# A change to a kernel

A Trainium2 kernel in raw Bass. Each change is traced through the code before it is run; then its result is given, and at the end why.

## The inputs

From the reference program:

~~~python
D_MODEL = 1024
BATCH = 1
SEQ = 256
DEPTH = 1
BLOCK = 128
EPS = 1e-6
MLA_HEADS = 8
MLA_NOPE = 64
MLA_ROPE = 32
MLA_V = 64
MLA_KV_RANK = 256
ROPE_THETA = 10000.0
DIL_PATTERNS = ((128, 1), (512, 4), (2048, 16))
N_DIL_GROUPS = 3
DIL_HEADS = 8
DIL_HEAD_DIM = 64
N_EXPERT_GROUPS = 4
EXPERTS_PER_GROUP = 8
N_EXPERTS = N_EXPERT_GROUPS * EXPERTS_PER_GROUP
TOP_K_EXPERT = 2
D_FF_EXPERT = 256
MLA_Q_COLS = MLA_HEADS * (MLA_NOPE + MLA_ROPE)
DIL_COLS = 3 * N_DIL_GROUPS * DIL_HEADS * DIL_HEAD_DIM
GATE_COLS = 2 * D_MODEL
IN_COLS = MLA_Q_COLS + MLA_KV_RANK + MLA_ROPE + DIL_COLS + GATE_COLS
DEPTH_2 = 2
HEAD_DIM = 128
MOBA_HEADS = 4
RET_HEADS = 4
MOBA_BLOCK = 256
MOBA_TOPK = 3
MOBA_QCHUNK = 32
RET_CHUNK = 128
CONV_WIDTH = 3
PEER_HEADS = 8
PEER_NKEYS = 128
PEER_NEXPERTS = PEER_NKEYS * PEER_NKEYS
PEER_TOPK = 16
PEER_DKEY = 256
PEER_TOKCHUNK = 128
N_EVEN = (DEPTH_2 + 1) // 2
N_ODD = DEPTH_2 // 2
MOBA_W = MOBA_HEADS * HEAD_DIM
RET_W = RET_HEADS * HEAD_DIM
def setup_inputs(seed=0):
    out = dict(first_inputs(seed))
    for name, value in second_inputs(seed + 1).items():
        if name != "x":
            out[name + "_2"] = value
    return out
def setup_inputs(seed=0):
    import zlib
    import numpy as np
    out = dict(_drawn_inputs(seed))
    spreads = {}
    factors = {'b_gate': 8.0,
     'q_norm_mla': 5.386,
     'k_norm_mla': 4.509,
     'q_norm_dil': 8.0,
     'b_router_group': 24.736,
     'b_router_expert': 3.621,
     'norm_ffn_2': 5.43,
     'final_norm_2': 8.004}
    for name, (base, spread) in spreads.items():
        noise = np.random.default_rng([zlib.crc32(name.encode()), seed]).standard_normal(out[name].shape)
        drawn = base * np.exp(spread * noise) if base else spread * noise
        out[name] = jnp.asarray(drawn.astype(out[name].dtype))
    for name, factor in factors.items():
        out[name] = (out[name] * factor).astype(out[name].dtype)
    return out
~~~

## The kernel

This version passes the check below. Parts that the changes do not touch are left out, as marked.

~~~python
from contextlib import ExitStack
import numpy as np
import concourse.bass as bass
from concourse import mybir
P = 128
F32 = mybir.dt.float32
I32 = mybir.dt.int32
U32 = mybir.dt.uint32
ALU = mybir.AluOpType
ACT = mybir.ActivationFunctionType
X = mybir.AxisListType.X
EPS = 1e-6
# ... lines 13 to 15 left out
NSLOT = 6
# ... lines 17 to 23 left out
NX = 13
NMORE = 10
NTILE = 16
# ... lines 27 to 30 left out
class Signal:
    def __init__(self, sem):
        self.sem, self.n, self.now, self.plan = sem, 0, {}, None
    def up(self, *names, by=1):
        self.n += by
        for name in names:
            self.now[name] = self.n
        return by
    def mark(self, name):
        self.now[name] = self.n
    def at(self, name):
        return self.now.get(name, 1) if self.plan is None else self.plan[name]
    def restart(self):
        self.plan, self.now, self.n = self.now, {}, 0
class Table:
# ... lines 46 to 49 left out
    def __getitem__(self, name):
        return self.now.get(name, self.missing) if self.plan is None else self.plan[name]
    def all_of(self, name):
        return (self.now if self.plan is None else self.plan).get(name, ())
# ... lines 54 to 66 left out
def build(nc, a, out):
    ctx = ExitStack()
    with ctx:
        def sb(name, shape, dt=F32):
            return ctx.enter_context(nc.sbuf_tensor(name, shape, dt))
# ... lines 72 to 79 left out
        landed = [signal(f"s_slot_landed{i}") for i in range(NSLOT + NX)]
# ... lines 81 to 85 left out
        slot_of, spent = table(0), table((pe.sem, 1))
# ... lines 87 to 100 left out
        def sm(*shape):
            n = int(np.prod(shape))
# ... lines 103 to 105 left out
            if len(shape) == 2:
                v = v.rearrange("p (a b) -> p a b", a=shape[0])
            if len(shape) == 3:
                v = v.rearrange("p (a b c) -> p a b c", a=shape[0], b=shape[1])
# ... lines 110 to 114 left out
        class Rings:
# ... lines 116 to 129 left out
                return b, before
            def drop(self, name):
                self.held.discard(bank_of[name])
            def next_slot(self, name, place=None):
                s = place
                if place is None:
                    s = self.slots[self.slot % len(self.slots)]
                    self.slot += 1
                before, self.tile[s] = self.tile[s], name
                slot_of[name] = s
                return s, before
            def rotate(self, slots):
                self.slot, self.slots = 0, slots
            def narrow(self, n):
                self.slot, self.slots = 0, range(n)
        bank_of = table(0)
        rings = Rings()
        mhalf = sm(64)
        norms = ("attn", "ffn", "mix0", "ffn20", "mix1", "ffn21", "fin")
        gain_of = {n: i % 2 for i, n in enumerate(norms)}
        gain_src = {"attn": a["norm_attn"][0], "ffn": a["norm_ffn"][0], "mix0": a["norm_mix_2"][0],
                    "ffn20": a["norm_ffn_2"][0], "mix1": a["norm_mix_2"][1], "ffn21": a["norm_ffn_2"][1],
                    "fin": a["final_norm_2"]}
        ssn = {n: sm(2) for n in norms}
        Pj = arena[:, 0:2 * 7712].rearrange("p (c n) -> p c n", c=2)
        off = 2 * 7712
        qd = arena[:, off:off + 3072].rearrange("p (j t) -> p j t", t=T)
        kd = arena[:, off + 3072:off + 6144].rearrange("p (j t) -> p j t", t=T)
        off += 6144
        Bm = arena[:, off:off + 3 * 128 + 3 * 256]
        off += 1152
        E_of = {"mla": [arena[:, off + 256 * i:off + 256 * (i + 1)] for i in range(4)],
                "dil": [arena[:, 0:768]] + [arena[:, off + 768 * i:off + 768 * (i + 1)] for i in range(3)]}
        off += 2304
        pt_at = off
        off += 1536
        kv_all = arena[:, off:off + 2048]
        kv = kv_all.rearrange("p (c n) -> p c n", c=2)
        kv4 = kv_all.rearrange("p (c h n) -> p c h n", c=2, h=8)
        assert off + 2048 <= AR
        kv_at = off
        PT_of = {"mla": [arena[:, pt_at + 256 * i:pt_at + 256 * (i + 1)] for i in range(4)],
                 "dil": [arena[:, at_ + 768 * i:at_ + 768 * (i + 1)] for at_ in (pt_at, kv_at) for i in range(2)]}
        RD_of = {"mla": arena[:, pt_at + 1024:pt_at + 1536], "dil": arena[:, kv_at + 1536:kv_at + 2048]}
        OT_of = {"mla": xn[:, 0, :].rearrange("p (k t) -> p k t", k=4),
                 "dil": xn[:, 1, :].rearrange("p (k t) -> p k t", k=4)}
        xflat = xn[:, :, :].rearrange("p c n -> p (c n)")
        K = xflat[:, 0:1536].rearrange("p (c h n) -> p c h n", c=2, h=8)
        ckT = xflat[:, 1536:2048].rearrange("p (k t) -> p k t", k=2)
        qT = qd[0:96, 0:8, :]
        kT = kd[0:96, 0:8, :]
        nckv = vecs[:, 0:256]
        scratch = gain[:, 0, :]
        rb = sm(36)
        rw = sm(8, 36)
        iota32, ids, iota128, ones, tri, tri32 = sm(36), sm(4), sm(P), sm(P), sm(P), sm(32)
        i32 = iota32[:, 0:32]
        posf, ang, kk_, sn, cs = sm(2), sm(2, 16), sm(2, 16), sm(2, 16), sm(2, 16)
        ssq = sm(2, 24)
        ssc = sm(2)
        mx = sm(4, 2)
        den = sm(16)
        rden = sm(8)
        rden64_of = {"mla": xn[:, 1, 0:512], "dil": scratch[:, 0:512]}
        ssd = sm(96)
        cw = sm(24)
        iota16 = sm(16)
        tops, hid = sm(2, 128), sm(2, 128)
        top3 = tops.rearrange("p c (h k) -> p c h k", h=8)
        hid3 = hid.rearrange("p c (h k) -> p c h k", h=8)
        gz = sm(4)
        def past(e, mark, *of):
            for s in of:
                if s.at(mark):
                    e.wait_ge(s.sem, s.at(mark))
        def chain(e, s):
            if s.n:
                e.wait_ge(s.sem, s.n)
        def load(e, name, src, place=None):
            s, before = rings.next_slot(name, place)
# ... lines 210 to 215 stand in the diff
            return kept_tile if s == NSLOT else arena[:, 2048 * (s - NSLOT):2048 * (s - NSLOT + 1)]
        def tile(e, name, n):
            s = slot_of[name]
            e.wait_ge(landed[s].sem, landed[s].at(name))
            return place_of(s) if n == 0 else place_of(s).rearrange("p (k c) -> p k c", k=n)
        def used(name):
            spent[name] = (pe.sem, pe.n)
        def parts(n, kn):
            per = min(max(1, 2048 // n), 4 if n == 512 else 8)
            return [(k, min(per, kn - k)) for k in range(0, kn, per)]
        def load_tiles(e, name, w, at_, c0, n, kn=8):
            for i, (k, m) in enumerate(parts(n, kn)):
                load(e, (name, c0, k), w[at_ + i])
        def product_part(e, name, c0, n, lhs, k, m, kn):
            if k == 0:
                for c in range(2):
                    rings.take((name, c0, c), hold=True)
            s = slot_of[(name, c0, k)]
            wt = ring[:, s, 0:m * n].rearrange("p (k c) -> p k c", k=m)
            e.wait_ge(landed[s].sem, landed[s].at((name, c0, k)))
            for c in range(2):
                b = bank_of[(name, c0, c)]
                before = bank_before[(name, c0, c)]
                if k == 0 and before is not None:
                    e.wait_ge(*emptied[before])
                for i in range(m):
                    r = e.matmul(banks[:, b, 0:n], lhs[:, k + i, c * P:(c + 1) * P], wt[:, i, :],
                                 start=(k + i == 0), stop=(k + i == kn - 1))
                r.then_inc(pe.sem, pe.up((name, c0, c)))
                if k + m == kn:
                    rings.drop((name, c0, c))
            used((name, c0, k))
        bank_before = table(None)
        take_plain = rings.take
        def take(name, hold=False):
            b, before = take_plain(name, hold)
            bank_before[name] = before
            return b, before
        rings.take = take
        def product(e, name, c0, n, lhs, kn=8):
            for k, m in parts(n, kn):
                product_part(e, name, c0, n, lhs, k, m, kn)
        def chunk_product(e, kind, c0, c, k):
            name, s = (kind, c0, c), slot_of[(kind, c0, k)]
            if k == 0:
                _, before = rings.take(name, hold=True)
                if before is not None:
                    e.wait_ge(*emptied[before])
            wt = ring[:, s, :].rearrange("p (k c) -> p k c", k=4)
            e.wait_ge(landed[s].sem, landed[s].at((kind, c0, k)))
            for i in range(4):
                r = e.matmul(banks[:, bank_of[name], :], hT[:, k + i, c * P:(c + 1) * P], wt[:, i, :],
                             start=(k + i == 0), stop=(k + i == 7))
            r.then_inc(pe.sem, pe.up(name))
            if c == 1:
                used((kind, c0, k))
            if k == 4:
                rings.drop(name)
        def turn(e, name, blocks):
            b, before = rings.take(name)
            if before is not None:
                e.wait_ge(*emptied[before])
            m = blocks[0].shape[1]
            for i, s in enumerate(blocks):
                r = e.transpose(banks[0:m, b, i * P:(i + 1) * P], s, ident[:, :])
            r.then_inc(pe.sem, pe.up(name))
        def pe_idle_work(e, name, n, cols):
            b, before = rings.take(("idle", name))
            if before is not None:
                e.wait_ge(*emptied[before])
            for _ in range(n):
                r = e.matmul(banks[:, b, 0:cols.shape[1]], cols[:, 0:P], cols, start=True, stop=True)
            r.then_inc(pe.sem, pe.up(("idle", name)))
            emptied[("idle", name)] = (pe.sem, pe.n)
        def act_unload(e, name, dst, src):
            e.wait_ge(pe.sem, pe.at(name))
            e.copy(dst, src).then_inc(ac.sem, ac.up(name))
            emptied[name] = (ac.sem, ac.n)
        def dve_unload(e, name, dst, src):
            e.wait_ge(pe.sem, pe.at(name))
            e.tensor_copy(dst, src).then_inc(ve.sem, ve.up(name))
# ... lines 297 to 299 left out
        def gain_fetch(e, n):
            g = fetched("gain_" + n)
            e.dma_start(gain[:, gain_of[n], :], row(gain_src[n], D)).then_inc(g.sem, g.up("all", by=16))
# ... lines 303 to 307 left out
        def pool_rsqrt(e, s, name):
            e.wait_ge(ve.sem, ve.at(name))
            e.tensor_tensor(s, s, mhalf[:, 0:s.shape[1]], ALU.pow).then_inc(po.sem, po.up(name))
# ... lines 311 to 324 left out
        def pe_turn_chunk(e, n, c, src):
            for k in (0, 4):
                if n != "m":
                    e.wait_ge(ve.sem, ve.at(("xn", n, c, P * k)))
                turn(e, ("hT", n, c, k), [src[:, (k + i) * P:(k + i + 1) * P] for i in range(4)])
# ... lines 330 to 336 left out
        def sp_residual(e, n, w):
            for c0 in (0, 512):
                for k in (0, 4):
                    load(e, ("res" + n, c0, k), w[c0 // 256 + k // 4])
        def pe_residual(e, n, lhs, second, mid0, mid1, ready):
            def half(c, c0):
                name = ("res" + n, c0, "c", c)
                b, before = rings.take(name, hold=True)
                if before is not None:
                    e.wait_ge(*emptied[before])
                for k in (0, 4):
                    s = slot_of[("res" + n, c0, k)]
                    wt = ring[:, s, :].rearrange("p (k c) -> p k c", k=4)
                    e.wait_ge(landed[s].sem, landed[s].at(("res" + n, c0, k)))
# ... lines 351 to 424 left out
        def pe_pairs(e, tag, jobs, among):
            E, PT = E_of[tag], PT_of[tag]
            n_ = len(jobs) // 2
            def scores(i):
# ... lines 429 to 431 left out
                for at_, (b, h, g, col) in enumerate(plan):
                    name, part = (tag, "s", i, b), jobs[2 * i + h]["parts"][g]
                    if b not in seen:
                        seen.add(b)
                        _, before = rings.take(name)
                        if before is not None:
                            e.wait_ge(*emptied[before])
                    r = e.matmul(banks[:, bank_of[name], col:col + part[2]], part[0], part[1], start=True, stop=True)
# ... lines 440 to 450 left out
            def values(i):
                c, k, m = jobs[2 * i]["c"], i % 4, blocks_of(jobs[2 * i])
                name = (tag, "o", c)
                if k == 0:
                    _, before = rings.take(name, hold=True)
                    if before is not None:
# ... lines 457 to 476 left out
        def dve_pairs(e, tag, jobs, among):
            E = E_of[tag]
            n_ = len(jobs) // 2
            def softmax(n):
# ... lines 481 to 484 left out
                for b, h, g, col in score_plan(jobs[n - n % 2], jobs[n - n % 2 + 1]):
                    if h == n % 2:
                        name, part = (tag, "s", n // 2, b), job["parts"][g]
                        e.wait_ge(pe.sem, pe.at(name))
                        e.scalar_tensor_tensor(E[i][:, at_:at_ + part[2]], part[3], part[4],
                                               banks[:, bank_of[name], col:col + part[2]],
                                               ALU.mult, ALU.add).then_inc(ve.sem, ve.up())
                        emptied[name] = (ve.sem, ve.n)
                        at_ += part[2]
# ... lines 494 to 571 left out
        def sp_fill_step(e, c0, half):
            if c0 >= 5664 and half == 0:
                lo = c0 - 5664
                load(e, ("bias", c0), row(b_gate[lo:lo + 512], 512))
            load(e, ("in", c0, 4 * half), w_in[IN_AT[c0] + half])
# ... lines 577 to 582 left out
        def dve_fill_step(e, c0, half):
            if half and c0 >= 5664:
# ... lines 585 to 591 left out
                spent[("bias", c0)] = (ve.sem, ve.n)
# ... lines 593 to 613 left out
        def sync_first(e):
            for c in range(2):
                g = fetched(f"x{c}")
                e.dma_start(x[:, c, :], a["x"][0][c * P:(c + 1) * P, :]).then_inc(g.sem, g.up("all", by=16))
            g = fetched("ident")
            e.dma_start(ident[:, :], a["c_ident"]).then_inc(g.sem, g.up("all", by=16))
# ... lines 620 to 633 left out
        def tensor_first(e):
# ... lines 635 to 691 left out
            for c in range(2):
                e.wait_ge(ve.sem, ve.at(("dil", "OT", c)))
                for c0 in (0, 512):
                    name, s = ("o_dil", c0, c), slot_of[("o_dil", c0, 0)]
                    _, before = rings.take(name)
                    if before is not None:
                        e.wait_ge(*emptied[before])
                    e.wait_ge(landed[s].sem, landed[s].at(("o_dil", c0, 0)))
# ... lines 700 to 708 left out
        def dve_headnorm(e, tag, v, ss, g, n):
            h = v.shape[1]
# ... lines 711 to 719 left out
        def dve_rope(e, v, c_, s_, half, tmp, name):
            h = v.shape[1]
# ... lines 722 to 851 left out
        def scalar_first(e):
# ... lines 853 to 858 left out
            for name, at, src in (("qn_dil", 448, "q_norm_dil"), ("kn_dil", 640, "k_norm_dil")):
                g = fetched(name)
                e.dma_start(vecs[:, at:at + 192],
                            row(a[src].rearrange("l g d -> (l g d)"), 192)).then_inc(g.sem, g.up("all", by=16))
# ... lines 863 to 934 left out
        def gpsimd_first(e):
# ... lines 936 to 940 left out
            def bring(name, dst, src):
                g = fetched(name)
                e.dma_start(dst, src).then_inc(g.sem, g.up("all", by=16))
# ... lines 944 to 1016 left out
        def sp_expert(e, n, h, part, second):
            name = ("x", n, h, part)
            s, before = rings.next_slot(name)
            if before is not None:
                e.wait_ge(*spent[before])
# ... lines 1022 to 1031 left out
            if n < NTILE:
                src = w_x[n + NTILE * h, part]
            elif isinstance(e, Counting):
                src = w_x[0, part]
            else:
                src = w_x[bass.ds(second[h], 1), part].rearrange("a p n -> (a p) n")
            e.dma_start(slot_tile(s), src).then_inc(landed[s].sem, landed[s].up(name, by=16))
        def sp_tiles(e, lo, hi):
            second = {}
            def fetch(n, parts_):
# ... lines 1042 to 1045 left out
                for part in parts_:
                    for h in range(2):
                        sp_expert(e, n, h, part, second.get(n))
# ... lines 1049 to 1053 left out
        def pe_tiles(e, lo, hi, came, also):
# ... lines 1055 to 1060 left out
            def weights(n, part, m):
                out_ = []
                for h in range(2):
                    s = slot_of[("x", n, h, part)]
                    e.wait_ge(landed[s].sem, landed[s].at(("x", n, h, part)))
                    out_.append(slot_tile(s).rearrange("p (k c) -> p k c", k=m))
                return out_
            def up(n):
                b, before = rings.take(("up", n), hold=True)
                e.wait_ge(ac.sem, ac.at(("gT", n, 0)))
                e.wait_ge(ve.sem, ve.at(("gT", n, 4)))
                if before is not None:
                    e.wait_ge(*emptied[before])
                for part in range(2):
                    wt = weights(n, part, 4)
                    for k in range(4):
                        for h in range(2):
                            r = e.matmul(banks[H * h:H * h + H, b, :], gT[:, n % 2, 4 * part + k, H * h:H * h + H],
                                         wt[h][:, k, :], start=(part == 0 and k == 0), stop=(part == 1 and k == 3))
                    r.then_inc(pe.sem, pe.up(("up", n)))
                    for h in range(2):
                        used(("x", n, h, part))
# ... lines 1083 to 1085 left out
            def down(n):
                e.wait_ge(ac.sem, ac.at(("heT", n)))
                wt = weights(n, 2, 2)
                for hf in range(2):
                    b, before = rings.take(("down", n, hf))
                    if before is not None:
# ... lines 1092 to 1116 left out
                    e.wait_ge(pe.sem, pe.at(("up", n - 2)))
                act_unload(e, ("gT", n, 0), gT[:, n % 2, 0:4, :], turned(("gT", n, 0), P, 4))
            def up(n):
                e.wait_ge(pe.sem, pe.at(("up", n)))
                if n - 2 >= lo:
                    e.wait_ge(pe.sem, pe.at(("heT", n - 2)))
                e.activation(he[:, n % 2, :], banks[:, bank_of[("up", n)], 0:256],
                             ACT.Silu).then_inc(ac.sem, ac.up(("silu", n)))
# ... lines 1125 to 1142 left out
                    e.wait_ge(pe.sem, pe.at(("up", n - 2)))
                dve_unload(e, ("gT", n, 4), gT[:, n % 2, 4:8, :], turned(("gT", n, 4), P, 4))
            def up(n):
                name = ("up", n)
                hv = he[:, n % 2, :]
                e.wait_ge(ac.sem, ac.at(("silu", n)))
                e.tensor_tensor(hv, hv, banks[:, bank_of[name], 256:512], ALU.mult).then_inc(ve.sem, ve.up(("he", n)))
                emptied[name] = (ve.sem, ve.n)
# ... lines 1151 to 1163 left out
        def pool_tiles(e, lo, hi, came, stored):
            def rows_in(n):
# ... lines 1166 to 1168 left out
                e.indirect_dma_start(xg[:, i, :], None, h_rows,
                                     bass.IndirectOffsetOnAxis(ap=tab_g[:, n:n + 1], axis=0), bounds_check=T - 1,
                                     oob_is_err=False).then_inc(came[i].sem, came[i].up(("xg", n), by=16))
# ... lines 1172 to 1176 left out
            for n in range(lo, hi):
# ... lines 1178 to 1182 left out
                e.indirect_dma_start(y_rows, bass.IndirectOffsetOnAxis(ap=tab_r[:, n:n + 1], axis=0), ys[:, i, :], None,
                                     bounds_check=2 * T - 1, oob_is_err=False).then_inc(
                                         stored[i].sem, stored[i].up(("ys", n), by=16))
# ... lines 1186 to 1199 left out
        def sync_moe(e):
# ... lines 1201 to 1206 left out
            over_branch(e, count_over(e), landed, lambda: sp_tiles(e, NTILE, NT))
            rings.narrow(NSLOT)
        def tensor_moe(e):
# ... lines 1210 to 1215 left out
            def router(e, c):
                b, before = rings.take(("lg", c), hold=True)
                if before is not None:
# ... lines 1219 to 1236 left out
            def bank(name):
                b, before = rings.take(name)
                if before is not None:
# ... lines 1240 to 1470 left out
        def scalar_moe(e):
            g = fetched("h_rows")
            def store_rows(e, c):
                e.wait_ge(ve.sem, ve.at(("xn", "ffn", c)))
                e.dma_start(h_rows[c * P:(c + 1) * P, :], xn[:, c, :]).then_inc(g.sem, g.up("all", by=16))
# ... lines 1476 to 1488 left out
            for c in range(2):
# ... lines 1490 to 1492 left out
                e.dma_start(yb[:, c], y_view[:, c]).then_inc(g.sem, g.up("all", by=16))
# ... lines 1494 to 1559 left out
        def sync_even(e):
            def bring(c, c0, k, place):
                load(e, even_tile(c, c0, k), w_e[c0 // 256 + k // 4], place)
            def bring_join(c, c0, k, place):
                load(e, join_tile(c, c0, k), w_e_out[c0 // 256 + k // 4], place)
# ... lines 1565 to 1585 left out
            load(e, ("wq", 0, 0), a["c_w_q"][0, 0], NSLOT + 3)
            load(e, ("wq", 0, 1), a["c_w_q"][0, 1], NSLOT + 4)
# ... lines 1588 to 1593 left out
        def pe_even_in(e, c, c0, k):
            name, t = ("even", c0, c), even_tile(c, c0, k)
            if k == 0:
                _, before = rings.take(name, hold=True)
                if before is not None:
# ... lines 1599 to 1611 left out
        def pe_moba_scores(e, c, g):
            w_ = P * (c + 1)
            b, before = rings.take(("ms", c, g))
            if before is not None:
# ... lines 1616 to 1627 left out
        def pe_moba_values(e, c, g):
            name = ("moba", "o", c)
            if g == 0:
                _, before = rings.take(name, hold=True)
                if before is not None:
# ... lines 1633 to 1643 left out
        def pe_ret_scores(e, c, g):
            w_ = P * (c + 1)
            b, before = rings.take(("rs", c, g))
            if before is not None:
# ... lines 1648 to 1655 left out
        def pe_ret_values(e, c):
            b, before = rings.take(("ro", c))
            if before is not None:
# ... lines 1659 to 1671 left out
        def pe_join(e, c, c0, k):
            name, t = ("joined", c, c0), join_tile(c, c0, k)
            if k == 0:
                _, before = rings.take(name, hold=True)
                if before is not None:
# ... lines 1677 to 1850 left out
        def scalar_even(e):
# ... lines 1852 to 1854 left out
            for name, dst, src in (("tab", tab, a["c_rope2"]), ("dec0", dec0, decay[:, :, 0:P]),
                                   ("dec1", dec1, decay[:, :, P:3 * P])):
                g = fetched(name)
                e.dma_start(dst, src).then_inc(g.sem, g.up("all", by=16))
# ... lines 1859 to 1861 left out
            e.dma_start(kt, a["c_keys"][0]).then_inc(g.sem, g.up("all", by=16))
            g = fetched("conv")
            e.dma_start(cw, a["c_conv"]).then_inc(g.sem, g.up("all", by=16))
# ... lines 1865 to 1922 left out
        w_q, w_odd, w_odd_out = a["c_w_q"], a["c_odd_w_in"], a["c_odd_w_out"]
        def on_dve(m):
            return m // SEG in (1, 2) and m % 4 == 3 or m >= LAST - 4 and m % 2 == 1
        OB = ((("cg", 0), ("hx", 0), ("bg", 0), ("cg", 1), ("hx", 1), ("bg", 1)),
              (("bg", 1), ("hx", 1), ("cg", 1), ("cg", 0), ("hx", 0), ("bg", 0)))
        part_at = {(c, *part): j for c in range(2) for j, part in enumerate(OB[c])}
# ... lines 1929 to 1932 left out
            return 1 if j == min(part_at[c, "cg", hf], part_at[c, "hx", hf]) else 2
        KEPT = {("hx", 1, 0): NSLOT, ("hx", 1, 4): 3, ("bg", 1, 0): 4, ("bg", 1, 4): 5}
        KEPT_Q = {3: 4, 4: 5, 5: NSLOT, 6: 3, 7: None}
        def odd_tile(c, j, k):
            part = (*OB[c][j], k)
            return ("odd", "both", *part) if part in KEPT else ("odd", c, j, k)
        def q_tile(c, h):
            return ("wq", 1, "both", h) if h in KEPT_Q else ("wq", 1, c, h)
        OCOL = {"bg": 0, "cg": 1024, "hx": 2048}
        beside = {}
        choices_at = {0: (0, 0, 1, 5)}
        def put(p, *what):
            beside.setdefault(p, []).append(what)
        def norm_steps(p, n, c):
            put(p, "square", n, c)
            put(p + 1, "mean", n, c)
            put(p + 2, "normed", n, c)
        def head_steps(p, c, h):
            for i in range(8):
                put(p + i, "q", c, h, i)
            put(p + 9, "sc", c, h)
        put(0, "out1", 1536)
        put(3, "out1", 2048)
        for i, c0 in enumerate((1024, 2560, 3072)):
            for k in (0, 4):
                put((4, 7, 10, 14, 17, 21)[2 * i + k // 4], "in1", c0, k)
        for i in range(6):
            put(6 + i, "rope1", i)
        for kind in range(4):
            put(24 + kind, "kind1", kind)
        for g in range(2):
            put(30 + g, "moba1", g)
            put(32 + g, "ret1", g)
            put(36 + g, "turn1", g)
            put(39 + g, "value1", g)
        put(41, "kept1")
        put(42, "joined1")
        put(43, "mean1")
        put(44, "gated1")
        put(46, "cat1")
        put(47, "side1", 0)
        put(48, "side1", 4)
        for i, (c0, k) in enumerate(((0, 0), (0, 4), (512, 0), (512, 4))):
            put((49, 53, 56, 60)[i], "join1", c0, k)
        put(62, "joined", 1)
        norm_steps(63, "ffn20", 1)
        put(67, "turn", "ffn20", 1)
        put(70, "gain", "ffn21", "ffn20")
        SCORES = [(9, 2, (0,)), (19, 3, (0,)), (35, 4, (0,)), (51, 5, (0,)), (70, 6, (0, 1)), (84, 7, (0, 1)),
                  (92, 0, (1,)), (100, 1, (1,)), (106, 2, (1,)), (110, 3, (1,)), (114, 4, (1,)), (118, 5, (1,))]
        for p, h, cs_ in SCORES:
            put(p, "scores", h, cs_)
        asked = [(0, (0,)), (1, (0,))] + [(h, cs_) for _, h, cs_ in SCORES]
        asked_before = {q: [r for r in asked[:i] if r[0] % 2 == q[0] % 2][-1:] for i, q in enumerate(asked)}
        asked_last = [[r for r in asked if r[0] % 2 == i][-1] for i in range(2)]
        choices_at[13] = (0, 0, 2, 4)
        for j in range(3, 16):
            choices_at[16 * (j - 2) + 8 + (2 if j == 6 else 0)] = (0, j // 8, j % 8, 3)
        put(SEG + 2, "keys")
        for c in range(2):
            base = SEG * (c + 1)
            norm_steps(base + 4, "mix1", c)
            put(base + 5, "edge", c)
            put(base + 7, "turn", "mix1", c)
            for j in range(6):
                for k in range(8):
                    put(base + 9 + 8 * j + k, "in", c, j, k)
            for hf, at_u, at_b in ((0, 26, 34), (1, 50, 58)) if c == 0 else ((1, 34, 42), (0, 50, 58)):
                put(base + at_u, "turn_u", c, hf)
                for k in range(4):
                    put(base + at_u + 2 + k, "conv", c, 4 * hf + k)
                put(base + at_b, "turn_b", c, hf)
            for hf in range(2):
                for k in range(8):
                    put(base + 60 + 8 * hf + k, "out", c, hf, k)
            norm_steps(base + 76, "ffn21", c)
            put(base + 79, "turn", "ffn21", c)
            for i, h in enumerate(HEADS[1, c]):
                late = 4 if (c, h) == (0, 3) else 0
                head_steps(base + (81, 91)[i] if i < 2 else base + SEG + 16 * (i - 2) - 2 + late, c, h)
# ... lines 2013 to 2018 stand in the diff
            load(e, ("wq", 0, 4), w_q[0, 4], 2)
            load(e, join_tile(1, 0, 0), w_e_out[0], 3)
            load(e, ("wq", 0, 5), w_q[0, 5], 4)
            load(e, join_tile(1, 0, 4), w_e_out[1], 5)
            load(e, join_tile(1, 512, 0), w_e_out[2], 3)
            load(e, join_tile(1, 512, 4), w_e_out[3], 5)
            load(e, ("wq", 0, 6), w_q[0, 6], 3)
            load(e, ("wq", 0, 7), w_q[0, 7], 5)
            for h in range(2):
                load(e, ("wq again", h), w_q[0, h], 5)
            e.wait_ge(ve.sem, ve.at(("joined", 1, 512)))
            for p in range(LAST):
                for what in beside.get(p, ()):
                    if what[0] == "in" and what[3] % 4 == 0:
                        _, c, j, k = what
                        part, hf = OB[c][j]
                        kept = KEPT.get((part, hf, k))
# ... lines 2036 to 2049 stand in the diff
            wt = tile(e, t, 8)
            if 1 in cs_:
                await_hT(e, "ffn20", 1)
            b, before = rings.take(("q", L, h, cs_))
            if before is not None:
                e.wait_ge(*emptied[before])
            for f in range(2):
                for k in range(8):
                    r = e.matmul(banks[:, b, f * T + lo:f * T + hi], wt[:, k, f * P:(f + 1) * P], hT[:, k, lo:hi],
                                 start=(k == 0), stop=(k == 7))
            r.then_inc(pe.sem, pe.up(("q", L, h, cs_)))
            used(t)
            b, before = rings.take(("sc", L, h, cs_))
            if before is not None:
                e.wait_ge(*emptied[before])
            g = fetched(f"kt{L}")
            e.wait_ge(g.sem, g.at("all"))
            e.wait_ge(ac.sem, ac.at(("q", L, h, cs_)))
            for c in cs_:
                for f in range(2):
                    r = e.matmul(banks[:, b, (2 * c + f) * P:(2 * c + f + 1) * P],
                                 qp[h % 2][:, f * T + c * P:f * T + (c + 1) * P], kt[:, 2 * h + f, :],
                                 start=True, stop=True)
            r.then_inc(pe.sem, pe.up(("sc", L, h, cs_)))
        def act_score(e, L, h, cs_):
            lo, hi = P * cs_[0], P * (cs_[-1] + 1)
            for h_, c_ in asked_before[h, cs_]:
                e.wait_ge(pe.sem, pe.at(("sc", L, h_, c_)))
            act_unload(e, ("q", L, h, cs_), qp[h % 2].rearrange("p (f t) -> p f t", f=2)[:, :, lo:hi],
                       banks[:, bank_of[("q", L, h, cs_)], :].rearrange("p (f t) -> p f t", f=2)[:, :, lo:hi])
            e.wait_ge(pe.sem, pe.at(("sc", L, h, cs_)))
            b = bank_of[("sc", L, h, cs_)]
            if 0 in cs_:
                if h >= 2:
                    e.wait_ge(ve.sem, ve.at(("scfree", L, 0, h - 2)))
                e.copy(sc0[h % 2], banks[:, b, 0:256]).then_inc(ac.sem, ac.up(("sc", L, 0, h)))
            if 1 in cs_:
                e.copy(sc1[h], banks[:, b, 256:512]).then_inc(ac.sem, ac.up(("sc", L, 1, h)))
            emptied[("sc", L, h, cs_)] = (ac.sem, ac.n)
        def head_before(c, h):
            if c:
                return ("sc", 1, 1, h + 2) if h < 6 else ("sc", 1, 0, h)
            return ("sc", 1, 0, h - 2) if h >= 2 else ("sc", 0, *asked_last[h])
        def pe_beside(e, what):
            kind = what[0]
            if kind == "in1":
                pe_even_in(e, 1, what[1], what[2])
            if kind == "kind1":
                pe_turn_kind(e, 1, what[1])
            if kind == "moba1":
                pe_moba_scores(e, 1, what[1])
            if kind == "ret1":
                pe_ret_scores(e, 1, what[1])
            if kind == "turn1":
                pe_moba_turn(e, 1, what[1])
            if kind == "value1":
                pe_moba_values(e, 1, what[1])
            if kind == "kept1":
                pe_ret_values(e, 1)
            if kind == "side1":
                pe_turn_cat(e, 1, what[1])
            if kind == "join1":
                pe_join(e, 1, what[1], what[2])
            if kind == "scores":
                pe_score(e, 0, what[1], what[2])
            if kind == "turn":
                _, n, c = what
                pe_turn_chunk(e, n, c, xn[:, c, :])
            if kind == "in":
                _, c, j, k = what
                name, w = ("O", c, j), odd_tile(c, j, k - k % 4)
                if k == 0:
                    _, before = rings.take(name, hold=True)
                    if before is not None:
                        e.wait_ge(*emptied[before])
                    await_hT(e, "mix1", c)
                wt = tile(e, w, 4)
                r = e.matmul(banks[:, bank_of[name], :], hT[:, k, c * P:(c + 1) * P], wt[:, k % 4, :],
                             start=(k == 0), stop=(k == 7))
                if k % 4 == 3:
# ... lines 2130 to 2141 left out
            if kind == "out":
                _, c, hf, k = what
                name, w = ("oddres", c, hf), ("oddout", c, hf, k - k % 4)
                if k == 0:
                    _, before = rings.take(name, hold=True)
                    if before is not None:
                        e.wait_ge(*emptied[before])
                    for part in range(2):
                        e.wait_ge(ve.sem, ve.at(("y", c, part)))
# ... lines 2151 to 2157 left out
            if kind == "q":
                _, c, h, i = what
                name = ("q", 1, c, h)
                if i == 0:
                    _, before = rings.take(name, hold=True)
                    if before is not None:
# ... lines 2164 to 2166 left out
                wt = tile(e, q_tile(c, h), 8)
# ... lines 2168 to 2171 left out
                if i == 7:
                    r.then_inc(pe.sem, pe.up(name))
                    used(q_tile(c, h))
                    rings.drop(name)
            if kind == "sc":
                _, c, h = what
                b, before = rings.take(("sc", 1, c, h))
                if before is not None:
# ... lines 2180 to 2186 left out
        def act_beside(e, what):
# ... lines 2188 to 2210 left out
            if kind == "keys":
                e.wait_ge(pe.sem, pe.at(("sc", 0, *asked[-1])))
                g = fetched("kt1")
                e.dma_start(kt, a["c_keys"][1]).then_inc(g.sem, g.up("all", by=16))
# ... lines 2215 to 2312 left out
        def dve_choose(e, L, c, h):
# ... lines 2314 to 2354 left out
            for s_, src, dst in ((0, pu_hi, e1), (1, pu_lo, e2)):
                chain(e, ve)
                step(e.tensor_copy(af, src))
# ... lines 2358 to 2387 left out
        def pe_position(e, p):
            for what in beside.get(p, ()):
# ... lines 2390 to 2395 left out
        def pe_value(e, m):
            L, c, h, k = SLOTS[m]
            first, last = m % SEG == 0, m == last_on_pe(m)
            if first:
                for hf in range(2):
                    _, before = rings.take(("acc", L, c, hf), hold=True)
                    if before is not None:
# ... lines 2403 to 2411 left out
        def dve_position(e, p, choices):
# ... lines 2413 to 2428 left out
            for what in beside.get(p, ()):
# ... lines 2430 to 2462 left out
        def act_position(e, p):
            if p < LAST:
# ... lines 2465 to 2471 left out
                if not on_dve(p):
                    e_before = diag_before[p]
                    if e_before is not None:
# ... lines 2475 to 2478 left out
            for what in beside.get(p, ()):
# ... lines 2480 to 2486 left out
        for m in range(LAST):
# ... lines 2488 to 2492 left out
            row_before.append(last_in.get(b))
# ... lines 2494 to 2496 left out
        def pool_ask(e, m):
            L, c, h, k = SLOTS[m]
            b, m_ = row_of[m], row_before[m]
            if m_ is not None:
                s = ve if on_dve(m_) else pe
                e.wait_ge(s.sem, s.at(("v", m_)))
            elif b in first_tile:
                e.wait_ge(*spent[first_tile[b]])
# ... lines 2505 to 2508 left out
            e.indirect_dma_start(rows[:, b, :], None, table_uv,
                                 bass.IndirectOffsetOnAxis(ap=eix[:, c, 16 * h + k:16 * h + k + 1], axis=0)).then_inc(
                                     row_in[b].sem, row_in[b].up(("uv", m), by=16))
# ... lines 2512 to 2521 left out
        def pool_peer(e):
            for m in range(AHEAD):
                pool_ask(e, m)
            for p in range(LAST):
                if p + AHEAD < LAST:
                    pool_ask(e, p + AHEAD)
                for what in beside.get(p, ()):
# ... lines 2529 to 2532 left out
        def sync(e):
# ... lines 2534 to 2539 left out
            e.dma_start(out[0, 0:P, :], xn[:, 0, :]).then_inc(g.sem, g.up("all", by=16))
            g = fetched("out1")
            for c0 in (0, 512):
                e.wait_ge(ve.sem, ve.at(("xn", "fin", 1, c0)))
                e.dma_start(out[0, P:2 * P, c0:c0 + 512], xn[:, 1, c0:c0 + 512]).then_inc(g.sem, g.up("all", by=16))
# ... lines 2545 to 2587 left out
        for part in (sync, tensor, vector, scalar, gpsimd):
            part(count)
# ... lines 2590 to 2634 left out
def kernel(**inputs):
# ... lines 2636 to 2642 left out
    gate, up, down = [np.asarray(data.pop(n))[0] for n in ("w_gate", "w_up", "w_down")]
# ... lines 2644 to 2656 left out
    w_q = np.asarray(data.pop("peer_w_q_2"))
    data["c_w_q"] = np.stack([by_tiles(w_q[i], range(0, 2048, 256), 256, 8) for i in range(2)])
# ... lines 2659 to 2663 left out
    for name, v in data.items():
        arrays[f"in_{name}_dram"] = v
        args[name] = nc.dram_tensor(f"in_{name}_dram", v.shape, mybir.dt.from_np(v.dtype),
                                    kind="ExternalInput").ap()
    outs = [nc.dram_tensor(f"out_{i}_dram", shape, mybir.dt.from_np(np.dtype(dt)), kind="ExternalOutput").ap()
            for i, (shape, dt) in enumerate(_OUTS)]
# ... lines 2670 to 2672 left out
~~~

## The check

Each version is built for the chip and then run in the instruction-level simulator with its race detector on. The run must end, and the outputs must be finite and agree with the reference within bounds. A version can fail by a data race, a semaphore race, a deadlock, NaN or inf, wrong values, a read of memory that it has not written, or a refusal by the build. The simulator fills memory that was never written with NaN and refuses most reads of bytes that still belong to an earlier tile.

## Change 1, to the kernel above

~~~diff
--- before.py
+++ after.py
@@ -210,6 +210,13 @@
             if before is not None:
                 e.wait_ge(*spent[before])
             e.dma_start(place_of(s)[:, 0:src.shape[1]], src).then_inc(landed[s].sem, landed[s].up(name, by=16))
+        def load_shared(e, name, src, place=None):
+            s, before = rings.next_slot(name, place)
+            if before is not None:
+                e.wait_ge(*spent[before])
+            n = src.shape[1]
+            e.dma_start(place_of(s)[0:120, 0:n], src[0:120, :]).then_inc(landed[s].sem, landed[s].up(by=16))
+            e.dma_start(place_of(s)[120:128, 0:n], src[120:128, :]).then_inc(landed[s].sem, landed[s].up(name, by=16))
         def place_of(s):
             if s < NSLOT:
                 return ring[:, s, :]
@@ -2013,6 +2020,10 @@
                 choices_at[base + (100, 112)[i] if i < 2 else base + SEG + 16 * (i - 2) + 8 + late] = (1, c, h, 3)
         put(2 * SEG + 20, "gain", "fin", "mix1")
         norm_steps(3 * SEG + 4, "fin", 0)
+        loads = [0]
+        def load_row_phase(e, name, src, place=None):
+            loads[0] += 1
+            (load_shared if loads[0] % 5 == 0 else load)(e, name, src, place)
         def sync_peer(e):
             load(e, ("wq", 0, 2), w_q[0, 2], 0)
             load(e, ("wq", 0, 3), w_q[0, 3], 1)
@@ -2036,14 +2047,14 @@
                         if kept is None or c == 0:
                             if kept == NSLOT:
                                 rings.narrow(3)
-                            load(e, odd_tile(c, j, k), w_odd[(OCOL[part] + 512 * hf) // 256 + k // 4], kept)
+                            load_row_phase(e, odd_tile(c, j, k), w_odd[(OCOL[part] + 512 * hf) // 256 + k // 4], kept)
                     if what[0] == "out" and what[3] % 4 == 0:
                         _, c, hf, k = what
-                        load(e, ("oddout", c, hf, k), w_odd_out[2 * hf + k // 4])
+                        load_row_phase(e, ("oddout", c, hf, k), w_odd_out[2 * hf + k // 4])
                     if what[0] == "q" and what[3] == 0:
                         _, c, h, _ = what
                         if c == 0 or h not in KEPT_Q:
-                            load(e, q_tile(c, h), w_q[1, h], KEPT_Q.get(h))
+                            load_row_phase(e, q_tile(c, h), w_q[1, h], KEPT_Q.get(h))
         def pe_score(e, L, h, cs_):
             lo, hi = P * cs_[0], P * (cs_[-1] + 1)
             t = ("wq again", h) if h < 2 and cs_ == (1,) else ("wq", L, h)
~~~

### Trace

1. The diff, hunk by hunk.
   - Hunk 1 adds `load_shared`. It writes one slot with two DMAs, rows 0:120 and 120:128, each adding 16 to `landed[s]`; only the second records `name`.
   - Hunk 2 adds the list `loads = [0]` and `load_row_phase`, which picks `load_shared` on every fifth call.
   - Hunk 3 sends three loads of `sync_peer` through it: `odd_tile`, `("oddout", ...)` and `q_tile`. Slots, sources and names are the same as before.

2. Is the split itself legal? The two row ranges cover 128 rows without overlap. `w_q[1, h]` and the `w_odd` tiles are two-dimensional sources, the same that `load` takes, slicing the slot by `src.shape[1]`. The Trainium skill (DMA: Bandwidth & Descriptors) picks k as the largest divisor up to 16: 120 rows give 15 engines and 8 rows give 8. The sequencer supplies the rest of each 16. Partition starts of 0 and 120 are DMA operands, not compute operands. This closes.

3. Does sharing one semaphore hurt a consistent split? Let `landed[s]` stand at V. `up(by=16)` gives V+16 with no name; `up(name, by=16)` gives V+32 under the name. A reader in `tile` does `e.wait_ge(landed[s].sem, landed[s].at(name))`, which is V+32. Both full increments are needed for that value. The same skill page warns that two DMAs in flight on one semaphore can fill an intermediate count, but V+32 is the whole sum. Before the next use of the slot, `e.wait_ge(*spent[before])` makes SP wait for the PE reader. With equal plan and emission, the pair is safe.

4. Are plan and emission equal? `Signal.at` returns `self.now.get(name, 1) if self.plan is None else self.plan[name]`. `restart` does `self.plan, self.now, self.n = self.now, {}, 0`. `for part in (sync, tensor, vector, scalar, gpsimd): part(count)` runs every engine program once for counting. The emitted program then waits on values from that plan. Signals restart from 0. Is `loads` restarted too? It is created once, in the body of `build`, and `sync_peer` does not set it back. No printed line resets it. It therefore carries the total N of the counting run into emission, and the choice repeats only if N is a multiple of 5.

5. Count N.
   - "in": for c=0, j runs 0..5 and k is 0 or 4, so 12 loads. For c=1 the test `if kept is None or c == 0` skips the four keys of `KEPT`: hx 1 at 0 and 4, bg 1 at 0 and 4. That leaves 8. Sum 20.
   - "out": c, hf and k at 0 or 4 give 8.
   - "q": with eight heads per `HEADS[1, c]`, c=0 gives 8. For c=1 `h not in KEPT_Q` leaves heads 0, 1, 2, so 3. Key 7 counts as present although its place is None. Sum 11.
   - N = 20 + 8 + 11 = 39, and 39 % 5 = 4.
   The definition of `HEADS` is left out; eight entries follow from `PEER_HEADS = 8` and the two-plus-six layout of the `head_steps` positions. The calls lie in positions below `LAST` if that is four segments.

6. Walk the two passes by load index i.
   - Counting: split at i = 5, 10, 15, 20, 25, 30, 35; seven splits.
   - Emission: the counter starts at 39, so i=1 makes it 40 and is split. Splits fall at i = 1, 6, 11, 16, 21, 26, 31, 36; eight splits.
   The patterns share no index.

7. First trip, i=1: tile `("odd", 0, 0, 0)`, the cg 0 tile. Let its slot be s, with value V before, equal in both passes because all earlier loads use `load`. The plan holds V+16 for the name. Emission issues two DMAs that raise the semaphore to V+32. PE, at kind "in" with k=0, calls `tile(e, w, 4)` and waits for V+16. The increments of the 120-row DMA and of the 8-row DMA can both meet that wait, in any mix. The skill states that DMAs are not completed in issue order and that engines post their +1 separately. For example, the sequencer's immediate shares are 1 and 8, and the rest may come from either. So the wait does not prove that rows 0:120 or rows 120:128 have landed, and the second set of increments is not ordered with it. The matmul then reads all 128 rows.

8. Could something else order it? SP waits on `spent[before]` only before a later load of the same slot, after the PE read. The PE waits nearby concern `emptied` and hT, not this transfer. No printed wait demands V+32 before the first matmul.

9. Middle trip, i=5: tile bg 0 at k=0. The plan has W+32, emission supplies only 16. PE waits for W+32 with W+16 in the semaphore, unless an excess from an earlier split sits in the same slot. Load 1 is the only earlier excess, and it uses another slot if the rotation is over six. The rotation at this point is set by `rings.narrow(NSLOT)` at the end of `sync_moe`, so it is over six. With no excess, PE stops here, and SP later stops on `spent` for that slot. This is a hang, but it lies after the reader of load 1.

10. Last trips: i=35 is planned double and emitted single; i=36 is the reverse. Later uses inherit shifted bases, so mismatches persist across slots. The counts are wrong throughout, not only at one tile.

11. Weighing. The split is sound by itself, but the unreset counter makes plan and emission disagree, since 39 is not a multiple of 5. The earliest fault is the wait at V+16, which two unordered DMAs can satisfy; the unordered read of the slot goes with it, and the shortage at load 5 would hang afterwards. The forecast is a semaphore race, with the deadlock as the nearest alternative should the detector let the first wait through.

Verdict before the run: it fails with a semaphore race (chance of passing: 5 in 100).

### Result

The version failed with a semaphore race.

~~~text
SemaphoreRace: PE (I-4200) waits for semaphore $104 s_slot_landed0 >= 288, which can be met by SP (I-698) (incremented it to 288) and also by SP (I-699) (incremented it to 304): on hardware the wait may pass after either.
~~~

## Trying a fix

Step 7, resting on steps 4 and 5: V is 272, so the planned wait is `s_slot_landed0` >= 288, while the emitted split adds 16 by I-698 to 288 and 16 by I-699 to 304. Restarting `loads` in each pass cures it.

~~~diff
--- before.py
+++ after.py
@@ -2026,4 +2026,5 @@
             (load_shared if loads[0] % 5 == 0 else load)(e, name, src, place)
         def sync_peer(e):
+            loads[0] = 0
             load(e, ("wq", 0, 2), w_q[0, 2], 0)
             load(e, ("wq", 0, 3), w_q[0, 3], 1)
~~~

Counting and emission now both split calls 5, 10, 15 and so on, so every planned count equals the emitted one and each reader waits for both increments. Later loads of a slot come after `spent`. The remaining risk is a left-out reader of these tiles or a second fault hidden so far; the two row ranges cover the tile, so passing is likely. Chance of passing: 92 in 100.

The patched version passed the check.

The run confirms that restarting `loads` in each pass leaves no fault the check can see; the patched version was not run on a chip. The patch cures the fault and gives up nothing: every fifth phase load is still split. Defining `loads` and `load_row_phase` inside `sync_peer` would do as well. The left-out reader feared in the forecast did not show.

## Why change 1 failed

By the message, the wait planned for one DMA may pass after either half of the split. As step 7 shows, the increments of the two halves can also fill the count in a mix, before either half has wholly landed. With two DMAs in flight on one semaphore, an increment that a wait does not count is safe only if ordered after the wait or after the counted ones. Before the change one DMA filled each name, and `spent[before]` held back the next. A chip could be harmed; no run shows this on a chip.

The trace in hindsight. The forecast was right. Steps 4 to 7 decided it. Step 7 has one false reason: "because all earlier loads use `load`". `sp_expert` also fills slots, with its own `e.dma_start` and `by=16`; the bases still agree, as none of these depends on `loads`. Step 10's "The counts are wrong throughout" is too wide: load 2, for one, is single in both passes, and its count is shifted only if its slot had a split before it. Step 5 rested on the left-out `HEADS`, and said so. The result settles that a wait at the single value can be met by either of two increments. The shortage in step 9, a possible hang, was not shown by any run. The patched version does not have it, since both of its passes split the same loads.

To carry over. When a kernel's program functions run once to count semaphore values and again to emit, check that any Python state that selects how many increments are made gives the same choices in both passes. A counter does so if it is restarted for each pass, or if its total in the counting pass is a multiple of the selection period.
